# Zeroing and filling of the zero-padded key buffer on the GpSimd engine, with its semaphores

A Trainium2 kernel in raw Bass, reviewed for correctness before it was run.

## The reference

~~~python
import math
import jax, jax.numpy as jnp
from jax import lax
import numpy as np
D_MODEL = 2048
BATCH = 1
SEQ = 256
DEPTH = 2
HEAD_DIM = 64
BLOCK = 128
WINDOW = 128
A_HEADS = D_MODEL // HEAD_DIM
A_KV_HEADS = 4
A_GROUP = A_HEADS // A_KV_HEADS
A_Q_DIM = A_HEADS * HEAD_DIM
A_KV_DIM = A_KV_HEADS * HEAD_DIM
B_HEADS = D_MODEL // HEAD_DIM
B_DIM = B_HEADS * HEAD_DIM
REL_BUCKETS = 32
REL_MAX_DIST = 128
D_FF = 5632
CONV_WIDTH = 3
LN_EPS = 1e-5
ALPHA = (2 * DEPTH) ** 0.25
BETA = (8 * DEPTH) ** -0.25
SCALE = HEAD_DIM ** -0.5
N_A_LAYERS = (DEPTH + 1) // 2
N_B_LAYERS = DEPTH // 2
kernel_name = 'hybrid_swa_sink_fox_convffn_deepnorm'
def layer_norm(x, g, b):
    xf = x.astype(jnp.float32)
    mu = jnp.mean(xf, axis=-1, keepdims=True)
    xc = xf - mu
    var = jnp.mean(xc * xc, axis=-1, keepdims=True)
    y = xc * lax.rsqrt(var + LN_EPS)
    return (y * g.astype(jnp.float32) + b.astype(jnp.float32)).astype(x.dtype)
def t5_causal_bucket(dist):
    n = jnp.maximum(dist, 0)
    max_exact = REL_BUCKETS // 2
    nf = jnp.maximum(n, 1).astype(jnp.float32)
    large = max_exact + (jnp.log(nf / max_exact) / math.log(REL_MAX_DIST / max_exact)
                         * (REL_BUCKETS - max_exact)).astype(jnp.int32)
    large = jnp.minimum(large, REL_BUCKETS - 1)
    return jnp.where(n < max_exact, n, large)
def swa_sink_attention(x, w_qkv, w_o, sinks, rel_bias):
    B, S, _ = x.shape
    nb = S // BLOCK
    qkv = x @ w_qkv
    q = qkv[..., :A_Q_DIM].reshape(B, nb, BLOCK, A_KV_HEADS, A_GROUP, HEAD_DIM)
    k = qkv[..., A_Q_DIM:A_Q_DIM + A_KV_DIM].reshape(B, nb, BLOCK, A_KV_HEADS, HEAD_DIM)
    v = qkv[..., A_Q_DIM + A_KV_DIM:].reshape(B, nb, BLOCK, A_KV_HEADS, HEAD_DIM)
    def with_prev(t):
        prev = jnp.concatenate([jnp.zeros_like(t[:, :1]), t[:, :-1]], axis=1)
        return jnp.concatenate([prev, t], axis=2)
    kb, vb = with_prev(k), with_prev(v)
    s = jnp.einsum('bnqkgd,bnskd->bnkgqs', q, kb).astype(jnp.float32) * SCALE
    qi = jnp.arange(BLOCK)
    kj = jnp.arange(2 * BLOCK)
    dist = (BLOCK + qi)[:, None] - kj[None, :]
    bias = rel_bias.astype(jnp.float32)[t5_causal_bucket(dist)]
    bias = jnp.transpose(bias, (2, 0, 1)).reshape(A_KV_HEADS, A_GROUP, BLOCK, 2 * BLOCK)
    kpos = jnp.arange(nb)[:, None] * BLOCK + kj[None, :] - BLOCK
    mask = ((dist >= 0) & (dist < WINDOW))[None] & (kpos >= 0)[:, None, :]
    mask = mask[:, None, None]
    s = jnp.where(mask, s + bias, -jnp.inf)
    sink = sinks.astype(jnp.float32).reshape(A_KV_HEADS, A_GROUP, 1, 1)
    m = jnp.maximum(jnp.max(s, axis=-1, keepdims=True), sink)
    p = jnp.exp(s - m)
    p = p / (jnp.sum(p, axis=-1, keepdims=True) + jnp.exp(sink - m))
    o = jnp.einsum('bnkgqs,bnskd->bnqkgd', p.astype(v.dtype), vb).reshape(B, S, A_Q_DIM)
    return o @ w_o
def forgetting_attention(x, w_qkvf, f_bias, w_o):
    B, S, _ = x.shape
    nb = S // BLOCK
    proj = x @ w_qkvf
    q = proj[..., :B_DIM].reshape(B, S, B_HEADS, HEAD_DIM).transpose(0, 2, 1, 3)
    k = proj[..., B_DIM:2 * B_DIM].reshape(B, S, B_HEADS, HEAD_DIM).transpose(0, 2, 1, 3)
    v = proj[..., 2 * B_DIM:3 * B_DIM].reshape(B, S, B_HEADS, HEAD_DIM).transpose(0, 2, 1, 3)
    fz = proj[..., 3 * B_DIM:].astype(jnp.float32) + f_bias.astype(jnp.float32)
    cum = jnp.cumsum(jax.nn.log_sigmoid(fz), axis=1).transpose(0, 2, 1)
    kpos = jnp.arange(S)
    def block(i):
        start = i * BLOCK
        qb = lax.dynamic_slice_in_dim(q, start, BLOCK, axis=2)
        cb = lax.dynamic_slice_in_dim(cum, start, BLOCK, axis=2)
        s = (jnp.einsum('bhqd,bhkd->bhqk', qb, k).astype(jnp.float32) * SCALE
             + cb[..., :, None] - cum[:, :, None, :])
        qpos = start + jnp.arange(BLOCK)
        s = jnp.where(kpos[None, :] <= qpos[:, None], s, -jnp.inf)
        p = jax.nn.softmax(s, axis=-1)
        return jnp.einsum('bhqk,bhkd->bqhd', p.astype(v.dtype), v)
    o = lax.map(block, jnp.arange(nb))
    o = jnp.transpose(o, (1, 0, 2, 3, 4)).reshape(B, S, B_DIM)
    return o @ w_o
def conv_ffn(x, w_up, conv_w, conv_b, w_down):
    h = x @ w_up
    c = h.shape[-1]
    h = lax.conv_general_dilated(h, conv_w[:, None, :].astype(h.dtype), window_strides=(1,),
                                 padding=[(CONV_WIDTH - 1, 0)],
                                 dimension_numbers=('NWC', 'WIO', 'NWC'),
                                 feature_group_count=c) + conv_b
    g, u = h[..., :D_FF], h[..., D_FF:]
    return (jax.nn.silu(g) * u) @ w_down
def setup_inputs(seed: int = 0) -> dict:
    key = jax.random.key(seed)
    ks = jax.random.split(key, 20)
    nrm = jax.random.normal
    f32 = jnp.float32
    x = nrm(ks[0], (BATCH, SEQ, D_MODEL), f32)
    din = D_MODEL ** -0.5
    a_w_qkv = jnp.concatenate([
        nrm(ks[1], (N_A_LAYERS, D_MODEL, A_Q_DIM), f32) * din,
        nrm(ks[2], (N_A_LAYERS, D_MODEL, A_KV_DIM), f32) * din,
        nrm(ks[3], (N_A_LAYERS, D_MODEL, A_KV_DIM), f32) * (din * BETA)], axis=-1)
    a_w_o = nrm(ks[4], (N_A_LAYERS, A_Q_DIM, D_MODEL), f32) * (A_Q_DIM ** -0.5 * BETA)
    a_sinks = nrm(ks[5], (N_A_LAYERS, A_HEADS), f32) * 0.5
    rel_bias = nrm(ks[6], (REL_BUCKETS, A_HEADS), f32) * 0.5
    b_w_qkvf = jnp.concatenate([
        nrm(ks[7], (N_B_LAYERS, D_MODEL, B_DIM), f32) * din,
        nrm(ks[8], (N_B_LAYERS, D_MODEL, B_DIM), f32) * din,
        nrm(ks[9], (N_B_LAYERS, D_MODEL, B_DIM), f32) * (din * BETA),
        nrm(ks[10], (N_B_LAYERS, D_MODEL, B_HEADS), f32) * (din * 0.5)], axis=-1)
    b_f_bias = 3.0 + 0.5 * nrm(ks[11], (N_B_LAYERS, B_HEADS), f32)
    b_w_o = nrm(ks[12], (N_B_LAYERS, B_DIM, D_MODEL), f32) * (B_DIM ** -0.5 * BETA)
    ffn_w_up = nrm(ks[13], (DEPTH, D_MODEL, 2 * D_FF), f32) * (din * BETA)
    ffn_conv_w = nrm(ks[14], (DEPTH, CONV_WIDTH, 2 * D_FF), f32) * (CONV_WIDTH ** -0.5)
    ffn_conv_b = nrm(ks[15], (DEPTH, 2 * D_FF), f32) * 0.02
    ffn_w_down = nrm(ks[16], (DEPTH, D_FF, D_MODEL), f32) * (D_FF ** -0.5 * BETA)
    ln_g = 1.0 + 0.02 * nrm(ks[17], (DEPTH, 2, D_MODEL), f32)
    ln_b = 0.02 * nrm(ks[18], (DEPTH, 2, D_MODEL), f32)
    return {'x': x, 'a_w_qkv': a_w_qkv, 'a_w_o': a_w_o, 'a_sinks': a_sinks, 'rel_bias': rel_bias,
            'b_w_qkvf': b_w_qkvf, 'b_f_bias': b_f_bias, 'b_w_o': b_w_o,
            'ffn_w_up': ffn_w_up, 'ffn_conv_w': ffn_conv_w, 'ffn_conv_b': ffn_conv_b,
            'ffn_w_down': ffn_w_down, 'ln_g': ln_g, 'ln_b': ln_b}
def reference(x, a_w_qkv, a_w_o, a_sinks, rel_bias, b_w_qkvf, b_f_bias, b_w_o,
              ffn_w_up, ffn_conv_w, ffn_conv_b, ffn_w_down, ln_g, ln_b):
    for i in range(DEPTH):
        j = i // 2
        if i % 2 == 0:
            y = swa_sink_attention(x, a_w_qkv[j], a_w_o[j], a_sinks[j], rel_bias)
        else:
            y = forgetting_attention(x, b_w_qkvf[j], b_f_bias[j], b_w_o[j])
        x = layer_norm(ALPHA * x + y, ln_g[i, 0], ln_b[i, 0])
        y = conv_ffn(x, ffn_w_up[i], ffn_conv_w[i], ffn_conv_b[i], ffn_w_down[i])
        x = layer_norm(ALPHA * x + y, ln_g[i, 1], ln_b[i, 1])
    return x
_drawn_inputs = setup_inputs
def setup_inputs(seed=0):
    import zlib
    import numpy as np
    out = dict(_drawn_inputs(seed))
    spreads = {}
    factors = {'a_sinks': 30.76, 'rel_bias': 3.714, 'b_f_bias': 34.2, 'ffn_conv_b': 8.0}
    for name, (base, spread) in spreads.items():
        noise = np.random.default_rng([zlib.crc32(name.encode()), seed]).standard_normal(out[name].shape)
        drawn = base * np.exp(spread * noise) if base else spread * noise
        out[name] = __import__('jax').numpy.asarray(drawn.astype(out[name].dtype))
    for name, factor in factors.items():
        out[name] = (out[name] * factor).astype(out[name].dtype)
    return out
~~~

## The kernel before

This version failed with a data race:

~~~text
RaceCondition: Serialization hazard (Pool instruction with Q7 core 0 writing SBUF partitions 64-79 then Pool instruction with Q7 core 4 writing SBUF partitions 64-79): the earlier instruction is Pool instruction #11 and engine Pool is only synchronized with Pool instructions through #10 when the current instruction issues; two Q7 cores both reading, or both writing, the same 16 SBUF partitions at the same time can corrupt data and hang the Pool engine (seen on trn2 hardware). Make the Pool engine wait for the earlier instruction's completion before it issues the current one.
Earlier instruction:
I-1502 :  PL Memset wait:S[gp_own]>=2 out=[dt.float32@kz_set+131072:[[2048, 64], [512, 4], [1, 256]]] mode=Const constant=0  update:S[kz_zeroed]++1
Current instruction:
I-1505 :  PL TensorScalarPtr wait:S[gp_in]>=32 out=[dt.float32@sinks_set+32:[[64, 128], [1, 32]]] in=[dt.float32@sinks_set:[[64, 128], [1, 32]], -1] op0=AluOpType.mult reverse0=False op1=AluOpType.bypass reverse1=False apply_transpose=False is_tensor_scalar_addr=False is_scalar_tensor_tensor=False is_tensor_tensor_scan=False negate_second_output=False  update:S[gp_own]++1
~~~

Parts that the change does not touch are left out, as marked.

~~~python
import math
from contextlib import ExitStack
import concourse.bass as bass
from concourse import mybir
FP32 = mybir.dt.float32
F32R = mybir.dt.float32r
ALU = mybir.AluOpType
ACT = mybir.ActivationFunctionType
P = 128
D = 2048
SEQ = 256
MT = SEQ // P
DEPTH = 2
HD = 64
HEADS = D // HD
KV_HEADS = 4
BUCKETS = 32
MAX_DIST = 128
D_FF = 5632
COLS = 512
KT = D // P
FT = D_FF // P
HG = 8
GROUPS = HEADS // HG
UP_PAIRS = D_FF // COLS
OUT_GROUPS = D // COLS
RING = 4
AHEAD = 3
LOW_AHEAD = 2
ALPHA = (2 * DEPTH) ** 0.25
SCALE = HD ** -0.5
LN_EPS = 1e-5
GP_COLS = slice(D - 5 * P, D)
DVE_FULL = (0, 1, 2, 4, 6)
FULLS = len(DVE_FULL)
MASKED = -3.0e38
SPAN = 3 * P
FIRST_STEP = 3
STEPS = HG + 3
KC = KT // 2
FC = FT // 2
CH_A_KV = 0
CH_A_Q = CH_A_KV + KC
CH_O = [CH_A_Q + GROUPS * KC]
CH_UP = [CH_O[0] + OUT_GROUPS * KC]
CH_DOWN = [CH_UP[0] + 2 * UP_PAIRS * KC]
CH_B = CH_DOWN[0] + OUT_GROUPS * FC
# ... lines 48 to 50 left out
CH_END = CH_DOWN[1] + OUT_GROUPS * FC
TURN_A_KV = 0
TURN_A_QT = 2
TURN_A_Q = 0
TURN_O = [(TURN_A_QT + GROUPS, TURN_A_Q + GROUPS)]
TURN_UP = [tuple(t + 2 for t in TURN_O[0])]
TURN_DOWN = [tuple(t + 2 * UP_PAIRS for t in TURN_UP[0])]
TURN_B = tuple(t + 2 for t in TURN_DOWN[0])
# ... lines 59 to 61 left out
TT_A = 0
TT_UP = [TT_A + 1 + GROUPS]
TT_B = TT_UP[0] + 2 * UP_PAIRS
TT_UP.append(TT_B + 2 * GROUPS)
LATE = KT - KT // GROUPS
OUT_DONE = 2 * KT - KT // GROUPS
WOVEN_OUT = [(i, k) for ks in (range(LATE), range(LATE, KT)) for i in range(2) for k in ks]
# ... lines 69 to 86 left out
def trunk(nc, x, a_w_qkv, a_w_o, a_sinks, rel_bias, b_w_qkvf, b_f_bias, b_w_o,
          ffn_w_up, ffn_conv_w, ffn_conv_b, ffn_w_down, ln_g, ln_b, out):
    ctx = ExitStack()
    with ctx:
        def sb(name, shape, dt=FP32, where=ctx):
            return where.enter_context(nc.sbuf_tensor(name, shape, dt))
        def sem(name):
            return ctx.enter_context(nc.semaphore(name))
# ... lines 95 to 120 left out
        with ExitStack() as mix:
# ... lines 122 to 124 left out
            qT = sb("qT", [P, 4, SEQ], FP32, mix)
            kz = sb("kz", [P, 4, 2, SEQ], FP32, mix)
            vv = sb("vv", [P, MT, COLS], FP32, mix)
            with ExitStack() as windowed:
                kTall = sb("kTall", [P, KV_HEADS, SEQ], FP32, windowed)
                vall = sb("vall", [P, MT, KV_HEADS * HD], FP32, windowed)
            fs = [sb(f"fs{i}", [HEADS, SEQ], FP32, mix) for i in range(9)]
            prob = sb("prob", [P, 4, SPAN], FP32, mix)
            probT = sb("probT", [P, 2, SPAN], FP32, mix)
            onorm = sb("onorm", [P, MT, 4 * HD], FP32, mix)
            nmax = sb("nmax", [P, MT, HG], FP32, mix)
            rsum = sb("rsum", [P, 2, MT, 4], FP32, mix)
# ... lines 137 to 150 left out
        ps = ctx.enter_context(nc.psum_tensor("ps", [P, 8, COLS], FP32))
        S_BANK, O_BANK, PT_BANK, X_BANK = 4, 6, 7, 4
        FIRST_BANK = X_BANK + 3
        rel_dram = nc.dram_tensor("rel_by_distance", (HEADS, SPAN), FP32).ap()
        cum_dram = nc.dram_tensor("minus_cumulated_decay", (HEADS, SEQ), FP32).ap()
# ... lines 156 to 164 left out
        last_tile0 = sem("last_tile0")
        tok_turned = sem("tok_turned")
        ident_ready = sem("ident_ready")
        par_turned = sem("par_turned")
        par_ready = sem("par_ready")
        xt_turned = sem("xt_turned")
        xt_full = sem("xt_full")
        first_turned = sem("first_turned")
        first_full = sem("first_full")
        first_high = sem("first_high")
        first_low = sem("first_low")
        xt_high = sem("xt_high")
        xt_low = sem("xt_low")
        scores_ready = sem("scores_ready")
        scores_used = sem("scores_used")
        probs_ready = sem("probs_ready")
        probsT_turned = sem("probsT_turned")
        probsT_ready = sem("probsT_ready")
        pv_done = sem("pv_done")
        o_ready = sem("o_ready")
        oT_turned = sem("oT_turned")
        oT_high = sem("oT_high")
        oT_low = sem("oT_low")
        rel_out = sem("rel_out")
        bias_ready = sem("bias_ready")
        kv_ready = sem("kv_ready")
        kz_zeroed = sem("kz_zeroed")
        conv_started = sem("conv_started")
        silu_done = sem("silu_done")
        prod_ready = sem("prod_ready")
        hid_high = sem("hid_high")
        hid_low = sem("hid_low")
        cw_ready = sem("cw_ready")
        var_ready = sem("var_ready")
        sd_ready = sem("sd_ready")
        norm_ready = sem("norm_ready")
        z0_ready = sem("z0_ready")
        z1_ready = sem("z1_ready")
        res_ready = sem("res_ready")
        wf_in = sem("wf_in")
        wf_high = sem("wf_high")
        wf_low = sem("wf_low")
        fz_done = sem("fz_done")
        decay_abs = sem("decay_abs")
        decay_exp = sem("decay_exp")
        decay_u = sem("decay_u")
        decay_ln = sem("decay_ln")
        cum_ready = sem("cum_ready")
        cum_turned = sem("cum_turned")
        cumq_ready = sem("cumq_ready")
        fin_ready = sem("fin_ready")
        fin_gp = sem("fin_gp")
        full_in = sem("full_in")
        out_done = sem("out_done")
        gp_in = sem("gp_in")
        dve_own = sem("dve_own")
        act_own = sem("act_own")
        gp_own = sem("gp_own")
        block = ctx.enter_context(nc.Block())
        def k_tiles(w):
            return w.rearrange("(k p) n -> p k n", p=P)
        def bank(s, m):
            return ps[:, 2 * s + m, :]
        def backwards(src):
            return src.rearrange("p (b t) -> p b t", t=P)[:, :, ::-1]
        def wait_free(eng, s, turns):
            for m in range(MT):
                eng.wait_ge(acc_free[s][m], turns)
        @block.sync
        def _(sp):
            def load_input(i):
                sp.dma_start(res[:, :, i * COLS:(i + 1) * COLS],
                             x[0].rearrange("(m p) d -> p m d", p=P)[:, :, i * COLS:(i + 1) * COLS]).then_inc(res_in[i], 16)
            def load_chunk(w, col, b4, loc, c):
                if not (isinstance(b4, int) and 4 * b4 + loc < RING):
                    sp.wait_ge(low_ready, b4 * 4 + (loc - RING + 1))
                sp.dma_start(raw[:, loc % RING], w[:, 2 * c:2 * c + 2, bass.ds(col, COLS)]).then_inc(raw_in[loc % RING], 16)
            def load_group(w, col, b4, loc0, chunks):
                for c in range(chunks):
                    load_chunk(w, col, b4, loc0 + c, c)
            wa = k_tiles(a_w_qkv[0])
            wb = k_tiles(b_w_qkvf[0])
            for c in range(KC):
                if c < 4:
                    load_input(c)
                load_chunk(wa, D, CH_A_KV // 4, c, c)
            with sp.Fori(0, GROUPS) as n:
                load_group(wa, n * COLS, n * (KC // 4) + CH_A_Q // 4, 0, KC)
            for l in range(DEPTH):
                if l == 1:
                    with sp.Fori(0, GROUPS) as n:
                        for part in range(3):
                            load_group(wb, n * COLS + part * D, n * (3 * KC // 4) + CH_B // 4, part * KC, KC)
                wo = k_tiles((a_w_o if l == 0 else b_w_o)[0])
                for loc, (i, k) in enumerate(WOVEN_OUT[::2]):
                    load_chunk(wo, i * COLS, CH_O[l] // 4, loc, k // 2)
                for i in range(2, OUT_GROUPS):
                    load_group(wo, i * COLS, CH_O[l] // 4, i * KC, KC)
                wu = k_tiles(ffn_w_up[l])
                with sp.Fori(0, UP_PAIRS) as n:
                    for i in range(2):
                        load_group(wu, n * COLS + i * D_FF, n * (2 * KC // 4) + CH_UP[l] // 4, i * KC, KC)
                wd = k_tiles(ffn_w_down[l])
                with sp.Fori(0, OUT_GROUPS // 2) as n:
                    for i in range(2):
                        load_group(wd, n * (2 * COLS) + i * COLS, n * (2 * FC // 4) + CH_DOWN[l] // 4, i * FC, FC)
            ov = out[0].rearrange("(m p) d -> p m d", p=P)
            for i in (0, 1, 3, 2):
                if i < 3:
                    cols = slice(i * COLS, min((i + 1) * COLS, GP_COLS.start))
                    sp.wait_ge(fin_ready, 2 * i + 2)
                else:
                    cols = GP_COLS
                    sp.wait_ge(fin_gp, 2)
                sp.dma_start(ov[:, :, cols], res[:, :, cols]).then_inc(out_done, 16)
            sp.wait_ge(out_done, 64)
        @block.gpsimd
        def _(gp):
            own = Links(gp, gp_own)
            own.link(gp.memset(ident[:, :], 0.0))
            gp.affine_select(out=ident[:, :], in_=ident[:, :], compare_op=ALU.not_equal, fill=1.0, base=0,
                             pattern=[[-1, P]], channel_multiplier=1).then_inc(ident_ready, 1)
            gp.dma_start(sinks[:, 0, :], a_sinks[0:1, :].to_broadcast([P, HEADS])).then_inc(gp_in, 16)
            gp.dma_start(relT[:, :], rel_bias.rearrange("b h -> h b"), allow_slow_non_contiguous=True).then_inc(gp_in, 16)
            own.link(gp.memset(reld[:, :], MASKED))
            gp.memset(kz[HD:P, :, 0, :], 0.0).then_inc(kz_zeroed, 1)
            gp.memset(kz[0:HD, :, 1, :], 0.0).then_inc(kz_zeroed, 1)
            gp.wait_ge(gp_in, 32)
            own.link(gp.tensor_scalar(sinks[:, 1, :], sinks[:, 0, :], -1.0, None, ALU.mult))
            for b in range(BUCKETS):
                ds_ = [d for d in range(P) if bucket(d) == b]
                lo, n = 2 * P - 1 - ds_[-1], len(ds_)
                last = gp.tensor_copy(reld[:, lo:lo + n], relT[:, b:b + 1].to_broadcast([HEADS, n]))
            own.link(last)
            gp.dma_start(rel_dram, reld[:, :]).then_inc(rel_out, 16)
            gp.wait_ge(rel_out, 16)
            for n in range(GROUPS):
                if n:
                    gp.wait_ge(scores_used, n * HG)
                off = n * (HG * SPAN)
                for lo, hi, at in ((P, SPAN, 0), (0, P, P)):
                    gp.dma_start(bias[:, :, lo:hi], bass.AP(rel_dram.tensor, off + at, [[1, P], [SPAN, HG], [1, hi - lo]])).then_inc(gp_in, 16)
                if n:
                    gp.wait_ge(probs_ready, n * HG)
                gp.tensor_copy(sinkc[:, :, :], sinks[:, :, n * HG:(n + 1) * HG])
                wait_free(gp, 0, TURN_A_KV + 2)
                if n:
                    gp.wait_ge(scores_ready, n * HG)
                for h in range(2):
                    half = slice(h * HD, (h + 1) * HD)
                    last = gp.tensor_copy(kz[half, 0, h, :], kTall[half, n, :])
                last.then_inc(kv_ready, 1)
                if n:
                    gp.wait_ge(pv_done, n * HG)
                gp.tensor_copy(vv[:, :, 0:HD], vall[:, :, n * HD:(n + 1) * HD]).then_inc(kv_ready, 1)
                gp.wait_ge(gp_in, n * 32 + 64)
                gp.wait_ge(kv_ready, n * 2 + 2)
                gp.sem_inc(bias_ready, 1)
            gp_loads = 32 + 32 * GROUPS
            def scale_residual(l, s, count, loads):
                row_g, row_b = ln_g[l, s:s + 1, :], ln_b[l, s:s + 1, :]
                for i in range(4):
                    cols = slice(i * COLS, (i + 1) * COLS)
                    gp.dma_start(lnp[:, 0, :], row_g[:, cols].to_broadcast([P, COLS])).then_inc(gp_in, 16)
                    gp.dma_start(lnp[:, 1, :], row_b[:, cols].to_broadcast([P, COLS])).then_inc(gp_in, 16)
                    loads += 32
                    gp.wait_ge(gp_in, loads)
                    gp.wait_ge(xt_turned, KC * (count + 1) + 2 * (i + 1))
                    for m in range(MT):
                        last = gp.tensor_tensor(res[:, m, cols], res[:, m, cols], lnp[:, 0, :], ALU.mult)
                    own.link(last)
                    for m in range(MT):
                        last = gp.tensor_tensor(res[:, m, cols], res[:, m, cols], lnp[:, 1, :], ALU.add)
                    last.then_inc(res_ready, 1)
                    gp.wait_ge(res_ready, 4 * count + i + 1)
                return loads
            def conv_weights(l):
                with gp.Fori(0, UP_PAIRS) as n:
                    for h in range(2):
                        wait_free(gp, h, n * 2 + TURN_UP[l][h])
                        gp.tensor_copy(cw[:, h], convcol[:, l, :, bass.ds(n * 4 + h * FT, 4)]).then_inc(cw_ready, 1)
            gp_loads = scale_residual(0, 0, 0, gp_loads)
            gp.wait_ge(par_ready, 5)
            conv_weights(0)
            gp.wait_ge(chunks_used, CH_B)
            gp.dma_start(wf[:, :, :], k_tiles(b_w_qkvf[0])[:, :, 3 * D:3 * D + HEADS]).then_inc(wf_in, 16)
            gp.dma_start(fbc[:, :], b_f_bias.rearrange("a h -> h a"), allow_slow_non_contiguous=True).then_inc(wf_in, 16)
            gp_loads = scale_residual(0, 1, 1, gp_loads)
            gp.wait_ge(cum_ready, 1)
            gp.dma_start(cum_dram, fs[8][:, :]).then_inc(gp_in, 16)
            gp_loads += 16
            gp.wait_ge(gp_in, gp_loads)
            gp.wait_ge(cumq_ready, 1)
            with gp.Fori(0, GROUPS) as n:
                own.enter(n, 2)
                gp.wait_ge(scores_used, n * HG + GROUPS * HG)
                off = n * (HG * SEQ)
                gp.dma_start(bias[:, :, P:SPAN], bass.AP(cum_dram.tensor, off, [[0, P], [SEQ, HG], [1, 2 * P]])).then_inc(gp_in, 16)
                gp.dma_start(bias[:, :, 0:P], bass.AP(cum_dram.tensor, off, [[0, P], [SEQ, HG], [1, P]])).then_inc(gp_in, 16)
                gp.wait_ge(gp_in, n * 32 + (gp_loads + 32))
                def add_query(a, m):
                    return gp.tensor_tensor(bias[:, :, a:a + P], bias[:, :, a:a + P],
                                            cumq[:, m, bass.ds(n * HG, HG)].unsqueeze(2).to_broadcast([P, HG, P]), ALU.add)
                add_query(P, 1)
                for a in (0, 2 * P):
                    last = gp.affine_select(out=bias[:, :, a:a + P], in_=bias[:, :, a:a + P], compare_op=ALU.is_ge,
                                            fill=MASKED, base=0, pattern=[[0, HG], [-1, P]], channel_multiplier=1)
                own.link(last)
                add_query(0, 0)
                own.link(add_query(2 * P, 1))
                gp.sem_inc(bias_ready, 1)
                own.leave(GROUPS)
            gp_loads += 32 * GROUPS
            gp_loads = scale_residual(1, 0, 2, gp_loads)
            conv_weights(1)
            gp.wait_ge(chunks_used, CH_DOWN[1])
            for i, src in enumerate((ln_g, ln_b)):
                gp.dma_start(lnfull[:, i, :], src[1, 1:2, :].to_broadcast([P, D])).then_inc(full_in, 16)
            gp.wait_ge(full_in, 32)
            for m in range(MT):
                gp.wait_ge(z0_ready, 3 * KC + m + 1)
                own.link(gp.tensor_tensor(res[:, m, GP_COLS], res[:, m, GP_COLS], lnfull[:, 0, GP_COLS], ALU.mult))
                gp.tensor_tensor(res[:, m, GP_COLS], res[:, m, GP_COLS], lnfull[:, 1, GP_COLS], ALU.add).then_inc(fin_gp, 1)
        @block.scalar
        def _(act):
            own = Links(act, act_own)
            def load_table(func):
                own.link(act.activation(warm[:, :], ident[:, 0:1], func))
            act.wait_ge(ident_ready, 1)
            load_table(ACT.Copy)
            def split(b4, loc):
                if isinstance(b4, int) and 4 * b4 + loc >= CH_END:
                    return
                act.wait_ge(raw_in[loc % RING], b4 * 16 + 16 * (loc // RING + 1))
                if not (isinstance(b4, int) and 4 * b4 + loc < RING):
                    act.wait_ge(chunks_used, b4 * 4 + (loc - RING + 1))
                act.activation(w_hi[:, loc % RING], raw[:, loc % RING], ACT.Copy).then_inc(high_ready, 1)
            def slots(b4, loc0, nk=KT):
                for k in range(nk):
                    if k == nk - 2:
                        split(b4, loc0 + k // 2 + AHEAD)
                    yield k
                    if k % 2 == 0 and k != nk - 2:
                        split(b4, loc0 + k // 2 + AHEAD)
            def split_run(b4, loc0, count):
                while loc0 % 4 and count:
                    split(b4, loc0)
                    loc0, count = loc0 + 1, count - 1
                if count >= 8:
                    with act.Fori(0, count // 4) as i:
                        for c in range(4):
                            split(i + (b4 + loc0 // 4), c)
                    loc0, count = loc0 + count // 4 * 4, count % 4
                for c in range(count):
                    split(b4, loc0 + c)
            def xt_evacuate(xi, l, s, g):
                if xi == 0:
                    act.wait_ge(xt_turned, g + 1)
                    src = ps[:, X_BANK + g % 4, :].rearrange("p (a t) -> p a t", a=2)
                else:
                    if g == 0:
                        act.wait_ge(first_full, xi)
                        act.activation(xh[:, 0, :], cg[:, 0, :], ACT.Copy).then_inc(first_high, 1)
                        act.wait_ge(xt_full, FULLS * (xi - 1) + 1)
                        act.activation(xh[:, 1, :], cg[:, 1, :], ACT.Copy).then_inc(xt_high, 1)
                        return
                    src = cg[:, 2 * (g % 2):2 * (g % 2) + 2, :]
                    if g in DVE_FULL:
                        act.wait_ge(xt_full, FULLS * (xi - 1) + DVE_FULL.index(g) + 1)
                    else:
                        act.wait_ge(xt_low, KC * xi + g - 1)
                        act.wait_ge(xt_turned, KC * xi + g + 1)
                        for a in range(2):
                            k = 2 * g + a
                            last = act.activation(cg[:, 2 * (g % 2) + a, :], ps[:, X_BANK + g % 4, a * SEQ:(a + 1) * SEQ],
                                                  ACT.Identity, scale=lncol[:, 0, l, s, k:k + 1], bias=lncol[:, 1, l, s, k:k + 1])
                        own.link(last)
# ... lines 442 to 449 left out
            def k_copy(batch):
                act.wait_ge(tok_turned, batch + 1)
                for h in range(2):
                    half = slice(h * HD, (h + 1) * HD)
                    last = act.activation(kz[half, 0:2, h, :], ps[half, 2 + 0, :].rearrange("p (a t) -> p a t", a=2), ACT.Copy)
                last.then_inc(acc_free[1][0], 1)
            def turned_copy(dst, s, batch):
# ... lines 457 to 499 left out
            def mixer_a():
# ... lines 501 to 503 left out
                for k in slots(CH_A_Q // 4, 0):
                    if k == 0:
                        act.wait_ge(chunks_used, CH_A_Q)
                        act.activation(vall[:, 0, :], bank(0, 0)[:, KV_HEADS * HD:], ACT.Copy)
                        both = tok[:, 0, :].rearrange("p (h c d) -> p h c d", c=2, d=HD)
                        for c in range(2):
                            last = act.activation(both[:, :, c, :], bank(0, 0)[:, 0:KV_HEADS * HD].rearrange("p (h d) -> p h d", d=HD), ACT.Copy)
                        last.then_inc(acc_free[0][0], 1)
                    if k == 2:
                        turned_copy(kTall, 0, TT_A)
                def turn(n, b4, nk=KT):
                    tok_copy(1, n + TT_A, SCALE)
# ... lines 516 to 630 left out
        def _(dve):
# ... lines 632 to 704 left out
            def k_copy(batch):
                dve.wait_ge(tok_turned, batch + 1)
                for h in range(2):
                    half = slice(h * HD, (h + 1) * HD)
                    last = dve.tensor_copy(kz[half, 2:4, h, :], ps[half, 2 + 1, :].rearrange("p (a t) -> p a t", a=2))
                last.then_inc(acc_free[1][1], 1)
            def turned_copy(dst, s, batch):
# ... lines 712 to 734 left out
            def out_norm(q, hc, quads, sink):
# ... lines 736 to 742 left out
                dve.wait_ge(oT_turned, quads + q)
                dve.tensor_tensor(onorm[:, :, :].rearrange("p m (j d) -> p (m j) d", d=HD),
                                  ps[:, O_BANK, :].rearrange("p (g d) -> p g d", d=HD),
                                  rden[:, q, :].unsqueeze(2).to_broadcast([P, MT * 4, HD]), ALU.mult).then_inc(o_ready, 1)
            def out_low(q, quads, kt, reverse):
                dve.wait_ge(oT_high, quads + (q + 1))
# ... lines 749 to 820 left out
            def mixer_a():
# ... lines 822 to 824 left out
                for k in slots(CH_A_Q // 4, 0):
                    if k == 0:
                        dve.wait_ge(chunks_used, CH_A_Q)
                        dve.tensor_copy(vall[:, 1, :], bank(0, 1)[:, KV_HEADS * HD:])
                        both = tok[:, 1, :].rearrange("p (h c d) -> p h c d", c=2, d=HD)
                        for c in range(2):
                            last = dve.tensor_copy(both[:, :, c, :], bank(0, 1)[:, 0:KV_HEADS * HD].rearrange("p (h d) -> p h d", d=HD))
                        last.then_inc(acc_free[0][1], 1)
                    if k == 2:
                        turned_copy(kTall, 0, TT_A)
                    if k == 7:
                        dve.wait_ge(par_turned, 1)
# ... lines 837 to 993 left out
        def _(pe):
# ... lines 995 to 1070 left out
            def attend(s, hc, quads, shared, first_waits, value_waits):
                if s < HG:
# ... lines 1073 to 1079 left out
                    o = ps[:, S_BANK + s % 2, :]
                    pe.matmul(o[:, 0:P], qT[:, s // 2, 0:P], kz[:, kt, s % 2, 0:P], start=True, stop=True)
                    pe.matmul(o[:, P:SPAN], qT[:, s // 2, P:SEQ], kz[:, kt, s % 2, :], start=True, stop=True).then_inc(scores_ready, 1)
                j = s - 2
                if 0 <= j < HG:
# ... lines 1085 to 1091 left out
                if 0 <= j < HG:
# ... lines 1093 to 1096 left out
                    pe.wait_ge(probsT_ready, hc + (j + 1))
                    cols = slice(0, HD) if shared else slice(j * HD, (j + 1) * HD)
                    o = [ps[:, O_BANK, m * 4 * HD + (j % 4) * HD:m * 4 * HD + (j % 4 + 1) * HD] for m in range(MT)]
                    pt = probT[:, j % 2, :]
                    pe.matmul(o[0], pt[:, 0:P], vv[:, 0, cols], start=True, stop=True)
                    pe.matmul(o[1], pt[:, P:2 * P], vv[:, 0, cols], start=True, stop=False)
                    pe.matmul(o[1], pt[:, 2 * P:SPAN], vv[:, 1, cols], start=False, stop=True).then_inc(pv_done, 1)
            def turn_out(q, quads):
                pe.wait_ge(o_ready, quads + (q + 1))
                for a in range(2):
                    for m in range(MT):
                        last = pe.transpose(ps[:, S_BANK + q, a * SEQ + m * P:a * SEQ + (m + 1) * P],
                                            onorm[:, m, a * P:(a + 1) * P], ident[:, :])
                last.then_inc(oT_turned, 1)
            def attention_slot(k, hc, quads, shared, first_waits, value_waits):
                if FIRST_STEP <= k < FIRST_STEP + STEPS:
                    attend(k - FIRST_STEP, hc, quads, shared, first_waits, value_waits)
                if k == 11:
                    pe.wait_ge(scores_used, hc + HG)
                    turn_out(0, quads)
                if k == 14:
                    turn_out(1, quads)
            def out_pair(l):
                for slot, (i, k) in enumerate(WOVEN_OUT):
                    s = (i + 1) % 2
                    if slot == 0:
                        pe.wait_ge(oT_low, 2 * GROUPS * l + 2 * (GROUPS - 1))
                    if i == 0 and k in (LATE, LATE + 2):
                        pe.wait_ge(oT_low, 2 * GROUPS * l + 2 * (GROUPS - 1) + (k - LATE) // 2 + 1)
                    if slot % 2 == 0:
                        pe.wait_ge(low_ready, CH_O[l] + slot // 2 + 1)
                    last = product(s, TURN_O[l][s], k, KT, oh, ol, (slot // 2) % RING)
                    if slot % 2 == 1:
                        last.then_inc(chunks_used, 1)
                    yield slot
            def mixer_a():
                for k in group(0, TURN_A_KV, CH_A_KV // 4, 0, before=x_ready(0), tile0=tok_tile0):
                    x_next(0, k)
                for k in group(1, TURN_A_Q, CH_A_Q // 4, 0, tile0=tok_tile0):
                    if k == 1:
                        turn_tok(0, TURN_A_KV + 1, 0, TURN_A_KV + 1)
                    if k == 5:
                        pe.wait_ge(par_in, 96)
                        rows = cg[:, :, :].rearrange("p m (a b) -> p (m a) b", b=P)
                        pe.transpose(ps[:, X_BANK, 0:P], cu[:, 0, 0:P], ident[:, :]).then_inc(par_turned, 1)
                        for l in range(DEPTH):
                            for w in range(4):
                                last = pe.transpose(ps[:, X_BANK + 1 + l, w * 2 * FT:(w + 1) * 2 * FT],
                                                    rows[0:2 * FT, 4 * l + w, :], ident[0:2 * FT, 0:2 * FT])
                            last.then_inc(par_turned, 1)
                pe.wait_ge(par_ready, 5)
                def woven(k, n):
                    if k == 1:
                        turn_tok(0, n - 1 + TURN_A_QT, 1, n + TURN_A_Q)
                    def first_waits():
                        wait_free(pe, 0, n + TURN_A_QT)
                        pe.wait_ge(kv_ready, 2 * n - 1)
                    attention_slot(k, (n - 1) * HG, (n - 1) * 2, True, first_waits, lambda: pe.wait_ge(kv_ready, 2 * n))
                with pe.Fori(0, GROUPS - 1) as i:
                    for k in group(1, i + (TURN_A_Q + 1), i * (KC // 4) + (CH_A_Q + KC) // 4, 0, tile0=tok_tile0):
                        woven(k, i + 1)
                for k in out_pair(0):
                    woven(k, GROUPS)
            def mixer_b():
                t0, t1 = TURN_B
                def woven(k, n):
                    def first_waits():
                        wait_free(pe, 1, n * 2 + t1)
                        wait_free(pe, 0, n * 3 - 1 + t0)
                    attention_slot(k, (n + (GROUPS - 1)) * HG, (n + (GROUPS - 1)) * 2, False, first_waits,
                                   lambda: wait_free(pe, 0, n * 3 + t0))
                def turn(n, b4, first=False):
                    for k in group(0, n * 3 + t0, b4, 0, before=x_ready(2) if first else None, tile0=tok_tile0):
                        if first:
                            x_next(2, k)
                        else:
                            woven(k, n)
                    if first:
                        pe.wait_ge(wf_low, 1)
                        o = ps[0:HEADS, 6, 0:SEQ]
                        for k in range(KT):
                            pe.matmul(o, wf_lo[:, k, :], xh[:, k, :], start=(k == 0), stop=False)
                            pe.matmul(o, wf_hi[:, k, :], xl[:, k, :], start=False, stop=False)
                            last = pe.matmul(o, wf_hi[:, k, :], xh[:, k, :], start=False, stop=(k == KT - 1))
                        last.then_inc(fz_done, 1)
                    for k in group(1, n * 2 + t1, b4, KC, tile0=tok_tile0):
                        if k == 1:
                            turn_tok(0, n * 3 + (t0 + 1), 0, n * 3 + (t0 + 1))
                        if first and k == 12:
                            pe.wait_ge(cum_ready, 1)
                            for m in range(MT):
                                last = pe.transpose(ps[:, 7, m * HEADS:(m + 1) * HEADS], fs[7][:, m * P:(m + 1) * P],
                                                    ident[0:HEADS, 0:HEADS])
                            last.then_inc(cum_turned, 1)
                    for k in group(0, n * 3 + (t0 + 2), b4, 2 * KC, tile0=v_tile0):
                        if k == 1:
                            turn_tok(1, n * 2 + (t1 + 1), 1, n * 2 + (t1 + 1))
                turn(0, CH_B // 4, first=True)
                with pe.Fori(0, GROUPS - 1) as i:
                    turn(i + 1, i * (3 * KC // 4) + (CH_B + 3 * KC) // 4)
                for k in out_pair(1):
                    woven(k, GROUPS)
            def out_projection(l):
                for i in range(2, OUT_GROUPS):
                    for k in group((i + 1) % 2, TURN_O[l][(i + 1) % 2] + 1, CH_O[l] // 4, i * KC, oh, ol,
                                   tile0=last_tile0 if i == OUT_GROUPS - 1 else None):
                        pass
            def mlp(l):
                t0, t1 = TURN_UP[l]
                def turn(n, b4, first=False):
                    for k in group(0, n * 2 + t0, b4, 0, before=x_ready(1 + 2 * l) if first else None, tile0=tok_tile0):
                        if first:
                            x_next(1 + 2 * l, k)
                        elif k == 2:
                            turn_tok(1, n * 2 + (t1 - 1), 1, n * 2 + (t1 - 1))
                    for k in group(1, n * 2 + t1, b4, KC, tile0=tok_tile0):
                        if k == 2:
                            turn_tok(0, n * 2 + (t0 + 1), 0, n * 2 + (t0 + 1))
                turn(0, CH_UP[l] // 4, first=True)
                with pe.Fori(0, UP_PAIRS - 1) as i:
                    turn(i + 1, i * (2 * KC // 4) + (CH_UP[l] + 2 * KC) // 4)
                last_turn = t1 + 2 * UP_PAIRS - 1
                turn_tok(1, last_turn, 1, last_turn)
                with pe.Fori(0, OUT_GROUPS // 2) as n:
                    for i in range(2):
                        for k in group(i, n + TURN_DOWN[l][i], n * (2 * FC // 4) + CH_DOWN[l] // 4, i * FC, hid_h, hid_l, FT,
                                       tile0=last_tile0 if i == 1 else None,
                                       before=lambda c: pe.wait_ge(hid_low, UP_PAIRS * (l + 1) - (1 if c < FC - 2 else 0))
                                       if c in (0, FC - 2) else None):
                            pass
            pe.wait_ge(ident_ready, 1)
            pe.wait_ge(kz_zeroed, 2)
            mixer_a()
            for l in range(DEPTH):
                if l == 1:
                    mixer_b()
                out_projection(l)
                mlp(l)
_INS = ['x', 'a_w_qkv', 'a_w_o', 'a_sinks', 'rel_bias', 'b_w_qkvf', 'b_f_bias', 'b_w_o',
        'ffn_w_up', 'ffn_conv_w', 'ffn_conv_b', 'ffn_w_down', 'ln_g', 'ln_b']
_OUTS = [((1, 256, 2048), 'float32')]
def kernel(**inputs):
    import numpy as _np
    import concourse.bacc as _bacc
    from concourse import mybir as _mybir
    from concourse.bass_utils import run_bass_kernel_spmd as _run
    nc = _bacc.Bacc("TRN2", target_bir_lowering=False, num_devices=1)
    arrays, args = {}, []
    for name in _INS:
        a = _np.ascontiguousarray(inputs[name])
        arrays[f"in_{name}_dram"] = a
        args.append(nc.dram_tensor(f"in_{name}_dram", a.shape, _mybir.dt.from_np(a.dtype), kind="ExternalInput").ap())
    for i, (shape, dtype) in enumerate(_OUTS):
        dt = _mybir.dt.from_np(_np.dtype(dtype))
        args.append(nc.dram_tensor(f"out_{i}_dram", shape, dt, kind="ExternalOutput").ap())
    trunk(nc, *args)
    r = _run(nc, [arrays], core_ids=[0])
    got = tuple(r.results[0][f"out_{i}_dram"] for i in range(len(_OUTS)))
    return got[0]
~~~

## The change

Attention scores contract over all 128 partitions: `qT` holds two heads, and `kz` holds one head's keys in its own 64 partitions with zeros in the other 64. The change clears `kz` with a single 128-partition memset instead of two half memsets. Each half copy of the windowed layer's keys then waits for its own completion before the next Pool instruction issues. `kv_ready` is raised by a separate increment after both halves have landed, and the waits on `kz_zeroed` are adjusted to one increment.

~~~diff
--- before.py
+++ after.py
@@ -286,10 +286,9 @@
                              pattern=[[-1, P]], channel_multiplier=1).then_inc(ident_ready, 1)
             gp.dma_start(sinks[:, 0, :], a_sinks[0:1, :].to_broadcast([P, HEADS])).then_inc(gp_in, 16)
             gp.dma_start(relT[:, :], rel_bias.rearrange("b h -> h b"), allow_slow_non_contiguous=True).then_inc(gp_in, 16)
             own.link(gp.memset(reld[:, :], MASKED))
-            gp.memset(kz[HD:P, :, 0, :], 0.0).then_inc(kz_zeroed, 1)
-            gp.memset(kz[0:HD, :, 1, :], 0.0).then_inc(kz_zeroed, 1)
+            gp.memset(kz[:, :, :, :], 0.0).then_inc(kz_zeroed, 1)
             gp.wait_ge(gp_in, 32)
             own.link(gp.tensor_scalar(sinks[:, 1, :], sinks[:, 0, :], -1.0, None, ALU.mult))
             for b in range(BUCKETS):
                 ds_ = [d for d in range(P) if bucket(d) == b]
@@ -309,12 +308,13 @@
                 gp.tensor_copy(sinkc[:, :, :], sinks[:, :, n * HG:(n + 1) * HG])
                 wait_free(gp, 0, TURN_A_KV + 2)
                 if n:
                     gp.wait_ge(scores_ready, n * HG)
+                gp.wait_ge(kz_zeroed, 1)
                 for h in range(2):
                     half = slice(h * HD, (h + 1) * HD)
-                    last = gp.tensor_copy(kz[half, 0, h, :], kTall[half, n, :])
-                last.then_inc(kv_ready, 1)
+                    own.link(gp.tensor_copy(kz[half, 0, h, :], kTall[half, n, :]))
+                gp.sem_inc(kv_ready, 1)
                 if n:
                     gp.wait_ge(pv_done, n * HG)
                 gp.tensor_copy(vv[:, :, 0:HD], vall[:, :, n * HD:(n + 1) * HD]).then_inc(kv_ready, 1)
                 gp.wait_ge(gp_in, n * 32 + 64)
@@ -1224,9 +1224,9 @@
                                        before=lambda c: pe.wait_ge(hid_low, UP_PAIRS * (l + 1) - (1 if c < FC - 2 else 0))
                                        if c in (0, FC - 2) else None):
                             pass
             pe.wait_ge(ident_ready, 1)
-            pe.wait_ge(kz_zeroed, 2)
+            pe.wait_ge(kz_zeroed, 1)
             mixer_a()
             for l in range(DEPTH):
                 if l == 1:
                     mixer_b()
~~~

## The check

The check is the build for the chip, then a run in the instruction-level simulator with its race detector on. The run must end, and the outputs must be finite and agree with the reference within bounds. The ways it can end:

A. it passes
B. a data race: two accesses to the same memory (SBUF, PSUM or DRAM) that nothing orders, a PSUM bank conflict among them
C. a semaphore race: a wait that different increments can meet, or an increment or clear that is not ordered with a wait and can change what the wait sees
D. deadlock or hang: instructions wait on each other for ever, whether the build finds the cycle, the simulator stops, or the run times out
E. NaN or inf turns up in an output or on the way
F. wrong values: finite, but they differ from the reference by more than the check allows
G. a read of memory that was never written or still holds another tile's data, or an access out of bounds
H. the build refuses the kernel: no space, an operand or instruction that the hardware rules do not allow, or a check of the builder such as low-precision accumulation
I. the chip stops the program with an error

## The review, before the run

**Pool against Pool, the reported hazard.** The report shows that an instruction starting at partition 64 puts Q7 core 0 on partitions 64-79, while a 128-partition instruction puts core 4 there. The Trainium skill's "GPSIMD Engine Reference" says consecutive Pool instructions are no barrier between cores.
- `gp.memset(kz[:, :, :, :], 0.0)` now has the same core mapping as the `sinks` scaling that follows it. The 32-partition `reld` work starts at partition 0, so it also agrees.
- The only Pool instruction left that starts at 64 is the `h = 1` copy. The `h = 0` copy before it is linked. The report's "wait:S[gp_own]>=2" after two links shows that a link increments and then waits at once. Synchronisation counts as a prefix ("through #10"), so the wait on `h = 0` also covers the `sinkc` copy.
- The `h = 1` copy is linked too, so the 128-partition `vv` copy cannot overlap it. Both the read and the write hazards are closed in all four trips.

**Memset against later writers of `kz`.** The memset now also covers the halves that hold keys. Pool's own copies follow `gp.wait_ge(kz_zeroed, 1)`. ACT and DVE write `kz` in `k_copy` only after `tok_turned`, which PE raises after `pe.wait_ge(kz_zeroed, 1)`. Ordered.

**`kz_zeroed` counts.** One increment, and both visible waits ask for 1. Nothing before the memset depends on PE, so no cycle arises.

**`kv_ready` counts.** Each trip gives one `sem_inc` and one from the `vv` copy, and Pool waits for `n * 2 + 2` before the next trip. PE waits for `2 * n - 1` (keys) and `2 * n` (values) for group n-1: 1/2, 3/4, 5/6, 7/8. The `sem_inc` follows the link's wait, so it publishes both copies. The `vv` increment cannot come first. `bias_ready` already uses the same pattern of link and then `sem_inc`.

**`gp_own`.** Eight more links in an unrolled Python loop raise the base before `own.enter(n, 2)`. The Fori body still has two links. Safe if `Links` keeps its count itself; that class is not shown.

**Reuse of `kz` and `vv`.** In the first layer, `kz[:, 0]` is rewritten after `scores_ready >= n * HG`, with eight increments per group, and `vv` after `pv_done >= n * HG`. In the second layer, PE issues a group's scores at k = 3..10 of the next turn. The key transposes that release `k_copy` come later in the same PE queue.

**`kTall` and `vall`.** They share memory with `fs`. Pool's reads finish before `kv_ready` 8, which PE awaits long before the decay work. `wait_free(gp, 0, TURN_A_KV + 2)` orders the copies after `turned_copy(kTall, ...)`.

**Shapes, PSUM, numerics.** Source and destination of each half copy are [64, 256]. Score outputs take 384 columns of one bank, and each is a complete group. Zero halves add exactly 0 to finite queries.

**Least trusted: zeros in the second layer.** `kz` belongs to `mix`, which closes before `ps` is allocated. The split hidden activations need 2 × 44 × 256 × 4 B = 88 KiB per partition, and residual, `xh`/`xl` and the weight ring take about 96 KiB. Against the roughly 208 KiB that the skill's "SBUF — State Buffer" page gives, `hid_h`/`hid_l` almost surely lie over `mix`. The late `wf` load behind `chunks_used >= CH_B` fits that.

The first FFN would then overwrite the zeros. `k_copy` rewrites only the key halves, and Pool never clears `kz` again. A refill could sit in the omitted ACT or DVE code of `mixer_b`.

Without one, an overlap with `hid_h` (rms near 0.15) moves scores by about 0.15, which is wrong values. An overlap with `hid_l` (near 1e-5) would be invisible. Three omitted tensors such as `oh`, `ol` and `bias` would put `kz` at 48-56 KiB, inside `hid_l`. This stays open, but it is no race, because PE is ordered after the hidden writes.

Chances: A 0.55, B 0.08, C 0.05, D 0.02, E 0.01, F 0.20, G 0.06, H 0.02, I 0.01.
Forecast: A.

## The result

The version read memory that it had not written, or went out of bounds.

~~~text
RuntimeError: Attempt to read data for sbuf tensor kz (id: 34) accessed memory that's potentially conflicting with
  - hid_l (line 92, 
~~~

## The repair

A later version passed the same check. Against the failing version:

~~~diff
--- before.py
+++ after.py
@@ -341,18 +341,19 @@
             def conv_weights(l):
                 with gp.Fori(0, UP_PAIRS) as n:
                     for h in range(2):
                         wait_free(gp, h, n * 2 + TURN_UP[l][h])
                         gp.tensor_copy(cw[:, h], convcol[:, l, :, bass.ds(n * 4 + h * FT, 4)]).then_inc(cw_ready, 1)
             gp_loads = scale_residual(0, 0, 0, gp_loads)
             gp.wait_ge(par_ready, 5)
             conv_weights(0)
             gp.wait_ge(chunks_used, CH_B)
+            gp.memset(kz[:, :, :, :], 0.0).then_inc(kz_zeroed, 1)
             gp.dma_start(wf[:, :, :], k_tiles(b_w_qkvf[0])[:, :, 3 * D:3 * D + HEADS]).then_inc(wf_in, 16)
             gp.dma_start(fbc[:, :], b_f_bias.rearrange("a h -> h a"), allow_slow_non_contiguous=True).then_inc(wf_in, 16)
             gp_loads = scale_residual(0, 1, 1, gp_loads)
             gp.wait_ge(cum_ready, 1)
             gp.dma_start(cum_dram, fs[8][:, :]).then_inc(gp_in, 16)
             gp_loads += 16
             gp.wait_ge(gp_in, gp_loads)
             gp.wait_ge(cumq_ready, 1)
             with gp.Fori(0, GROUPS) as n:
@@ -445,18 +446,19 @@
                 act.wait_ge(tok_tile0, batch + 1)
                 act.activation(tok[:, 0, :], bank(s, 0), ACT.Copy, scale=scale).then_inc(acc_free[s][0], 1)
             def q_copy(n):
                 act.wait_ge(tok_turned, n + TT_A + 1)
                 act.activation(qT[:, 0:2, :].rearrange("p a (m t) -> p (a m) t", t=P), backwards(bank(0, 0)), ACT.Copy).then_inc(acc_free[0][0], 1)
             def k_copy(batch):
                 act.wait_ge(tok_turned, batch + 1)
                 for h in range(2):
                     half = slice(h * HD, (h + 1) * HD)
+                    act.wait_ge(kz_zeroed, 2)
                     last = act.activation(kz[half, 0:2, h, :], ps[half, 2 + 0, :].rearrange("p (a t) -> p a t", a=2), ACT.Copy)
                 last.then_inc(acc_free[1][0], 1)
             def turned_copy(dst, s, batch):
                 act.wait_ge(tok_turned, batch + 1)
                 act.activation(dst[:, 0:2, :], bank(s, 0).rearrange("p (a t) -> p a t", a=2), ACT.Copy).then_inc(acc_free[s][0], 1)
             def attend(s, hc, sink):
                 if s < HG:
                     act.wait_ge(scores_used, hc + s + 1)
                     q, j = s // 4, s % 4
@@ -700,18 +702,19 @@
                 else:
                     dve.tensor_scalar(tok[:, 1, :], bank(s, 1), scale, None, ALU.mult).then_inc(acc_free[s][1], 1)
             def q_copy(n):
                 dve.wait_ge(tok_turned, n + TT_A + 1)
                 dve.tensor_copy(qT[:, 2:4, :].rearrange("p a (m t) -> p (a m) t", t=P), backwards(bank(0, 1))).then_inc(acc_free[0][1], 1)
             def k_copy(batch):
                 dve.wait_ge(tok_turned, batch + 1)
                 for h in range(2):
                     half = slice(h * HD, (h + 1) * HD)
+                    dve.wait_ge(kz_zeroed, 2)
                     last = dve.tensor_copy(kz[half, 2:4, h, :], ps[half, 2 + 1, :].rearrange("p (a t) -> p a t", a=2))
                 last.then_inc(acc_free[1][1], 1)
             def turned_copy(dst, s, batch):
                 dve.wait_ge(tok_turned, batch + 1)
                 dve.tensor_copy(dst[:, 2:4, :], bank(s, 1).rearrange("p (a t) -> p a t", a=2)).then_inc(acc_free[s][1], 1)
             def attend(s, hc, group, sink):
                 if s < HG:
                     if s == 0:
                         dve.wait_ge(bias_ready, group + 1)
~~~

## Which parts matter

Each of these was run through the same check:

- only the part of the repair at lines 350 to 350 (from `gp.dma_start(wf[:, :, :], k_tiles(b_w_qkvf[0])[:, :, 3 * D:3 * D + HEA`) of the failing version: failed with a data race ("RaceCondition: Single-core race (core 0) / WRITE(kz) without proper synchronization with prior op WRITE(kz) which is Pool instruction #116, but this WRITE is only synchronized with Pool instructions through #115. / Prior Instruction I-1686 :  PL Memset wait:S[chunks_used]>=336 out=[dt.float32@kz_set:[[2048, 128], [1, 2048]]] mode=Const constant=0  update:S[kz_zeroed]++1")
- only the part of the repair at lines 454 to 454 (from `last = act.activation(kz[half, 0:2, h, :], ps[half, 2 + 0, :].rearrang`) of the failing version: deadlocked ("DeadlockException: Deadlock detected! / simulate(): machine quiescent with 42 timeline(s) still parked — deadlock: /   core 0 I-11080: parked on SemWait { wait: SyncWait { sync_type: semaphore, id: 110, ant_name: Some("low_ready"), wait_mode: sem_ge_reg, wait_value: None, wait_reg: Some("SP_tmp_720") }, receive_overhead_ns: 0 }")
- only the part of the repair at lines 709 to 709 (from `last = dve.tensor_copy(kz[half, 2:4, h, :], ps[half, 2 + 1, :].rearran`) of the failing version: deadlocked ("DeadlockException: Deadlock detected! / simulate(): machine quiescent with 42 timeline(s) still parked — deadlock: /   core 0 I-11103: parked on SemWait { wait: SyncWait { sync_type: semaphore, id: 110, ant_name: Some("low_ready"), wait_mode: sem_ge_reg, wait_value: None, wait_reg: Some("SP_tmp_902") }, receive_overhead_ns: 0 }")
- the repair without its part at lines 350 to 350 (from `gp.dma_start(wf[:, :, :], k_tiles(b_w_qkvf[0])[:, :, 3 * D:3 * D + HEA`) of the failing version: deadlocked ("DeadlockException: Deadlock detected! / simulate(): machine quiescent with 44 timeline(s) still parked — deadlock: /   core 0 I-11107: parked on SemWait { wait: SyncWait { sync_type: semaphore, id: 110, ant_name: Some("low_ready"), wait_mode: sem_ge_reg, wait_value: None, wait_reg: Some("SP_tmp_902") }, receive_overhead_ns: 0 }")
- the repair without its part at lines 454 to 454 (from `last = act.activation(kz[half, 0:2, h, :], ps[half, 2 + 0, :].rearrang`) of the failing version: failed with a data race ("RaceCondition: Single-core race (core 0) / WRITE(kz) without proper synchronization with prior op WRITE(kz) which is Pool instruction #116, but this WRITE is only synchronized with Pool instructions through #115. / Prior Instruction I-1686 :  PL Memset wait:S[chunks_used]>=336 out=[dt.float32@kz_set:[[2048, 128], [1, 2048]]] mode=Const constant=0  update:S[kz_zeroed]++1")
- the repair without its part at lines 709 to 709 (from `last = dve.tensor_copy(kz[half, 2:4, h, :], ps[half, 2 + 1, :].rearran`) of the failing version: failed with a data race ("RaceCondition: Single-core race (core 0) / WRITE(kz) without proper synchronization with prior op WRITE(kz) which is Pool instruction #116, but this WRITE is only synchronized with Pool instructions through #115. / Prior Instruction I-1686 :  PL Memset wait:S[chunks_used]>=336 out=[dt.float32@kz_set:[[2048, 128], [1, 2048]]] mode=Const constant=0  update:S[kz_zeroed]++1")

## Why

**The fault.** `kz` is allocated from `mix` (`kz = sb("kz", [P, 4, 2, SEQ], FP32, mix)`), and that scope is closed before `ps` is allocated. Its bytes are therefore free for tensors allocated later. The tool's message names `hid_l` as one that holds bytes of `kz`.

The zeros of `kz` are written once, near the start of the Pool program: `gp.memset(kz[:, :, :, :], 0.0).then_inc(kz_zeroed, 1)`. The order of events is then as follows.

- The first layer's attention uses `kz` with its zeros intact.
- The first FFN writes `hid_l`, which replaces what lies under it.
- In the second layer `k_copy` on ACT and DVE writes only `kz[half, 0:2, h, :]` and `kz[half, 2:4, h, :]`. These are the 64 partitions of each slot that hold keys.
- The scores matmul `pe.matmul(o[:, 0:P], qT[:, s // 2, 0:P], kz[:, kt, s % 2, 0:P], start=True, stop=True)` reads all 128 partitions. The half that should be zero still holds bytes last written through `hid_l`, and the simulator refuses the read.

The message does not name the reading instruction. The scores matmuls are the only readers of `kz` in the printed code, and `hid_l` is filled only after the first layer's attention.

The changed lines do not cause this. The version before also cleared `kz` only at the start. It stopped earlier, at the Pool race, so this fault was not reached. The single memset, the linked half copies and `gp.sem_inc(kv_ready, 1)` stay in the passing version.

**The repair.** It has three parts.

- The second memset stands after `gp.wait_ge(chunks_used, CH_B)`. CH_B is 8 + 32 + 32 + 176 + 88 = 336, the value in the race message (`S[chunks_used]>=336`). By then PE has consumed every weight chunk of the first layer, the down projection included, so `hid_l` has been read for the last time there.
- `act.wait_ge(kz_zeroed, 2)` and `dve.wait_ge(kz_zeroed, 2)` keep the keys from being written before that memset completes.

This cures the fault, because the zeros are really written again. It does not merely silence the checker.

**What the runs of parts show.** The memset alone races with a later write of `kz`. Dropping only the ACT wait, or only the DVE wait, gives the same race against the same memset. All three parts are needed.

The waits without the memset deadlock, alone or together. The waiter is `k_copy`, which runs for the second layer after its `tok_turned` wait. The only increment of `kz_zeroed` stands far earlier in the Pool program, and no second one follows, so a wait for 2 can never be met. The message prints only an SP load parked on `low_ready`. That is a consequence further along, and the full chain is not printed.

That the whole repair passes also shows that `k_copy` is not needed before the second clear. The first layer fills `kz` through Pool's own copies from `kTall`.

**Not settled.** The message breaks off after its first listed conflict, so other tensors over `kz` are possible. How much of `kz` lies under `hid_l`, and whether the outputs would have left the bounds, is not shown.

## On a chip

Yes in kind: the second layer's scores would include the neighbouring head's queries multiplied by stale bytes instead of zeros, with no error shown to be raised. If those bytes are all low parts of split values in `hid_l`, the harm may be small; its size is not run. This rests on the code, since no skill page describes a guard on such reads.

## The review in hindsight

The review named the cause. Its section "Least trusted: zeros in the second layer" says that the first FFN would overwrite the zeros, that `k_copy` rewrites only the key halves and that Pool never clears `kz` again. It even gave a layout that would put `kz` inside `hid_l`. It then chose A.

The step that went wrong is "An overlap with `hid_l` (near 1e-5) would be invisible." That weighs the overlap only by its effect on the numbers. The simulator refuses the scores matmul's read of bytes that still belong to another tensor, whatever their size, so a real overlap without a refill leads to G before any output is compared. The review gave F 0.20 and G only 0.06.

The second weak step is "A refill could sit in the omitted ACT or DVE code". That possibility was allowed to carry the forecast, although the review itself said "This stays open". The printed evidence pointed the other way. The Pool program is printed almost whole and clears `kz` once, both `k_copy` functions are printed, and the scores matmul reads all 128 partitions.

The checks of the Pool ordering, of `kz_zeroed` and of `kv_ready` agree with the repair, which leaves those lines alone.

## What to carry to other kernels

Zeros written once into a tensor are lost when its scope has closed and another tensor given the same bytes is written. For each phase that uses such a tensor, check that every partition it reads, the padding included, is written in that phase. A refill must be ordered on both sides: after the last use of the tensor that borrowed the bytes, and before every engine that writes into or reads the refilled one. The runs of the repair's parts show the need for the order before the writers; the other orders were not run separately. When a change removes a race, look again at everything the program does after the old stopping point.
